# Start of the gate/up stage: product order, early weight loads held across a pool change, preparation lead, and placement of the spare raw tiles

A Trainium2 kernel in Tile, reviewed for correctness before it was run.

## The reference

~~~python
import jax, jax.numpy as jnp
from jax import lax
import numpy as np
D_MODEL = 2048
BATCH = 1
SEQ = 512
DEPTH = 1
N_HEADS = 16
QK_NOPE_DIM = 128
QK_ROPE_DIM = 64
QK_HEAD_DIM = QK_NOPE_DIM + QK_ROPE_DIM
V_HEAD_DIM = 128
Q_LORA_RANK = 512
KV_LORA_RANK = 512
ROPE_THETA = 10000.0
Q_BLOCK = 128
POOL_WINDOWS = (2, 4, 8, 16)
POOL_GROUPS = 4
POOL_GROUP_DIM = D_MODEL // 8
POOL_WIDTH = POOL_GROUPS * POOL_GROUP_DIM
N_BRANCHES = 2
D_FF = (8 * D_MODEL + 3 * 256 - 1) // (3 * 256) * 256
EPS = 1e-6
IN_SPLITS = (Q_LORA_RANK, KV_LORA_RANK, QK_ROPE_DIM, POOL_WIDTH, N_BRANCHES * D_MODEL)
D_IN = sum(IN_SPLITS)
kernel_name = "hybrid_pool_mla_gated_block"
def rmsnorm(x, g):
    x32 = x.astype(jnp.float32)
    inv = lax.rsqrt(jnp.mean(x32 * x32, axis=-1, keepdims=True) + EPS)
    return (x32 * inv).astype(x.dtype) * g
def apply_rope(t, positions):
    half = QK_ROPE_DIM // 2
    inv_freq = ROPE_THETA ** (-jnp.arange(half, dtype=jnp.float32) / half)
    ang = positions.astype(jnp.float32)[..., None] * inv_freq
    cos = jnp.cos(ang)[:, :, None, :]
    sin = jnp.sin(ang)[:, :, None, :]
    t32 = t.astype(jnp.float32)
    t1, t2 = t32[..., :half], t32[..., half:]
    out = jnp.concatenate([t1 * cos - t2 * sin, t2 * cos + t1 * sin], axis=-1)
    return out.astype(t.dtype)
def causal_multiscale_pool(u):
    B, S, _ = u.shape
    ug = u.reshape(B, S, POOL_GROUPS, POOL_GROUP_DIM)
    cs = jnp.cumsum(ug.astype(jnp.float32), axis=1)
    cs = jnp.pad(cs, ((0, 0), (1, 0), (0, 0), (0, 0)))
    t = jnp.arange(S)
    outs = []
    for g, w in enumerate(POOL_WINDOWS):
        cs_g = cs[:, :, g]
        lo = jnp.maximum(t + 1 - w, 0)
        window_sum = cs_g[:, t + 1] - cs_g[:, lo]
        count = (t + 1 - lo).astype(jnp.float32)
        outs.append(window_sum / count[None, :, None] - ug[:, :, g].astype(jnp.float32))
    return jnp.stack(outs, axis=2).astype(u.dtype)
def causal_block_attention(q, k, v):
    B, S, H, Dq = q.shape
    nb = S // Q_BLOCK
    qb = q.reshape(B, nb, Q_BLOCK, H, Dq).transpose(1, 0, 2, 3, 4)
    kpos = jnp.arange(S)
    scale = QK_HEAD_DIM ** -0.5
    def one_block(args):
        i, qi = args
        s = jnp.einsum('bqhd,bkhd->bhqk', qi, k, preferred_element_type=jnp.float32) * scale
        qpos = i * Q_BLOCK + jnp.arange(Q_BLOCK)
        mask = kpos[None, :] <= qpos[:, None]
        s = jnp.where(mask[None, None], s, -jnp.inf)
        p = jax.nn.softmax(s, axis=-1).astype(v.dtype)
        return jnp.einsum('bhqk,bkhd->bqhd', p, v)
    out = lax.map(one_block, (jnp.arange(nb), qb))
    return out.transpose(1, 0, 2, 3, 4).reshape(B, S, H, v.shape[-1])
def setup_inputs(seed: int = 0) -> dict:
    key = jax.random.key(seed)
    ks = jax.random.split(key, 24)
    def w(k, shape, fan_in):
        return jax.random.normal(k, shape, jnp.float32) * fan_in ** -0.5
    def gain(k, shape):
        return 1.0 + 0.02 * jax.random.normal(k, shape, jnp.float32)
    L = DEPTH
    return {
        "x": jax.random.normal(ks[0], (BATCH, SEQ, D_MODEL), jnp.float32),
        "positions": jnp.broadcast_to(jnp.arange(SEQ, dtype=jnp.int32), (BATCH, SEQ)),
        "attn_norm_g": gain(ks[1], (L, D_MODEL)),
        "w_in": w(ks[2], (L, D_MODEL, D_IN), D_MODEL),
        "b_gate": 0.02 * jax.random.normal(ks[3], (L, N_BRANCHES * D_MODEL), jnp.float32),
        "q_a_norm_g": gain(ks[4], (L, Q_LORA_RANK)),
        "w_q_b": w(ks[5], (L, Q_LORA_RANK, N_HEADS * QK_HEAD_DIM), Q_LORA_RANK),
        "kv_a_norm_g": gain(ks[6], (L, KV_LORA_RANK)),
        "w_kv_b": w(ks[7], (L, KV_LORA_RANK, N_HEADS * (QK_NOPE_DIM + V_HEAD_DIM)), KV_LORA_RANK),
        "q_norm_g": gain(ks[8], (L, QK_HEAD_DIM)),
        "k_norm_g": gain(ks[9], (L, QK_HEAD_DIM)),
        "w_attn_o": w(ks[10], (L, N_HEADS * V_HEAD_DIM, D_MODEL), N_HEADS * V_HEAD_DIM),
        "w_pool_grp": w(ks[11], (L, POOL_GROUPS, POOL_GROUP_DIM, POOL_GROUP_DIM), POOL_GROUP_DIM),
        "pool_scale": gain(ks[12], (L, POOL_GROUPS, POOL_GROUP_DIM)),
        "w_pool_o": w(ks[13], (L, POOL_WIDTH, D_MODEL), POOL_WIDTH),
        "w_out": w(ks[14], (L, D_MODEL, D_MODEL), D_MODEL),
        "ffn_norm_g": gain(ks[15], (L, D_MODEL)),
        "w_ffn_gate": w(ks[16], (L, D_MODEL, D_FF), D_MODEL),
        "w_ffn_up": w(ks[17], (L, D_MODEL, D_FF), D_MODEL),
        "w_ffn_down": w(ks[18], (L, D_FF, D_MODEL), D_FF),
    }
def reference(x, positions, attn_norm_g, w_in, b_gate, q_a_norm_g, w_q_b, kv_a_norm_g, w_kv_b,
              q_norm_g, k_norm_g, w_attn_o, w_pool_grp, pool_scale, w_pool_o, w_out,
              ffn_norm_g, w_ffn_gate, w_ffn_up, w_ffn_down):
    B, S, _ = x.shape
    offsets = list(np.cumsum(IN_SPLITS)[:-1])
    for l in range(DEPTH):
        h = rmsnorm(x, attn_norm_g[l])
        proj = h @ w_in[l]
        c_q, c_kv, k_rope, u_pool, gate_logits = jnp.split(proj, offsets, axis=-1)
        gates = jax.nn.sigmoid(gate_logits + b_gate[l])
        g_pool, g_attn = gates[..., :D_MODEL], gates[..., D_MODEL:]
        pooled = causal_multiscale_pool(u_pool)
        pooled = jnp.einsum('bsgc,gcd->bsgd', pooled, w_pool_grp[l]) * pool_scale[l]
        y_pool = pooled.reshape(B, S, POOL_WIDTH) @ w_pool_o[l]
        q = (rmsnorm(c_q, q_a_norm_g[l]) @ w_q_b[l]).reshape(B, S, N_HEADS, QK_HEAD_DIM)
        kv = (rmsnorm(c_kv, kv_a_norm_g[l]) @ w_kv_b[l]).reshape(B, S, N_HEADS, QK_NOPE_DIM + V_HEAD_DIM)
        k_nope, v = kv[..., :QK_NOPE_DIM], kv[..., QK_NOPE_DIM:]
        k_rope_h = jnp.broadcast_to(k_rope[:, :, None, :], (B, S, N_HEADS, QK_ROPE_DIM))
        k = jnp.concatenate([k_nope, k_rope_h], axis=-1)
        q = rmsnorm(q, q_norm_g[l])
        k = rmsnorm(k, k_norm_g[l])
        q = jnp.concatenate([q[..., :QK_NOPE_DIM], apply_rope(q[..., QK_NOPE_DIM:], positions)], axis=-1)
        k = jnp.concatenate([k[..., :QK_NOPE_DIM], apply_rope(k[..., QK_NOPE_DIM:], positions)], axis=-1)
        attn = causal_block_attention(q, k, v)
        y_attn = attn.reshape(B, S, N_HEADS * V_HEAD_DIM) @ w_attn_o[l]
        mixed = g_pool * y_pool + g_attn * y_attn
        x = x + mixed @ w_out[l]
        h2 = rmsnorm(x, ffn_norm_g[l])
        x = x + (jax.nn.silu(h2 @ w_ffn_gate[l]) * (h2 @ w_ffn_up[l])) @ w_ffn_down[l]
    return x
_drawn_inputs = setup_inputs
def setup_inputs(seed=0):
    import zlib
    import numpy as np
    out = dict(_drawn_inputs(seed))
    spreads = {}
    factors = {'attn_norm_g': 5.137,
     'b_gate': 8.0,
     'q_a_norm_g': 23.265,
     'kv_a_norm_g': 23.655,
     'q_norm_g': 21.419,
     'k_norm_g': 22.076,
     'pool_scale': 16.274,
     'ffn_norm_g': 14.948}
    for name, (base, spread) in spreads.items():
        noise = np.random.default_rng([zlib.crc32(name.encode()), seed]).standard_normal(out[name].shape)
        drawn = base * np.exp(spread * noise) if base else spread * noise
        out[name] = __import__('jax').numpy.asarray(drawn.astype(out[name].dtype))
    for name, factor in factors.items():
        out[name] = (out[name] * factor).astype(out[name].dtype)
    return out
~~~

## The kernel before

This version passed the check below.

Parts that the change does not touch are left out, as marked.

~~~python
import math
from contextlib import ExitStack
import concourse.bass as bass
import concourse.tile as tile
from concourse import mybir
from concourse._compat import with_exitstack
F32 = mybir.dt.float32
F32R = mybir.dt.float32r
I32 = mybir.dt.int32
AF = mybir.ActivationFunctionType
ALU = mybir.AluOpType
AX = mybir.AxisListType
S = 512
NT = S // 128
D = 2048
KT = D // 128
NH = 16
NPAIR = NH // 2
D_FF = 5632
FT = D_FF // 128
HT = FT // 2
EPS = 1e-6
QK = 192
NEG = -1.0e36
WINDOWS = (2, 4, 8, 16)
V_G1, V_GQA, V_GKVA, V_BG, V_PS, V_G2, V_GQ, V_GK = 0, 16, 20, 24, 56, 64, 80, 81
N_VEC = 82
RAW_BUFS, WSP_BUFS = 3, 5
WS_BUFS = 4
WARM = 8
FILLS = (2, 1, 2, 1, 2, 1, 1, 6)
class Unit:
    def __init__(self, ap, n, piece):
        self.ap, self.n = ap, n
        self.pieces = [Piece(self, o, piece) for o in range(0, n, piece)]
        self.ready = False
class Piece:
    def __init__(self, unit, off, n):
        self.unit, self.off, self.n = unit, off, n
        self.first, self.last = None, -1
# ... lines 41 to 45 left out
class Step:
    def __init__(self, run, i):
        self.run, self.first, self.last, self.unit = run, i, -1, None
class Program:
    def __init__(self):
        self.items, self.pieces, self.before, self.after = [], [], {}, {}
    def item(self, run, pieces=(), post=(), pre=()):
# ... lines 53 to 64 left out
        for d, f in pre:
            self.before.setdefault(max(0, i - d), []).append(f)
    def emit(self, load, split, start):
        units = list(dict.fromkeys(p.unit for p in self.pieces if p.unit))
        place = {u: n for n, u in enumerate(units)}
# ... lines 70 to 95 left out
def hybrid_block(ctx, tc, xT, pos, wcq, wckv, wkr, wu, wgp0, wgp, wga, wga3, wgrp, wpo, wq, wkv, wao, wo,
                 wg, wup, wdp, wds, vec, rgain, ident_d, mask_d, freq_d, cnt_d, out):
    nc = tc.nc
    act, dve, pool, pe = nc.scalar, nc.vector, nc.gpsimd, nc.tensor
    ctx.enter_context(tc.manual_schedule(engines={mybir.EngineType.PE}))
    const = ctx.enter_context(tc.tile_pool(name="const", bufs=1))
    slots = ctx.enter_context(tc.tile_pool(name="slots", bufs=36))
    dram = ctx.enter_context(tc.tile_pool(name="dram", bufs=1, space=bass.MemoryType.DRAM))
    psum = ctx.enter_context(tc.tile_pool(name="psum", bufs=2, space=bass.MemoryType.PSUM))
    phase = ExitStack()
    keep_ctx = ExitStack()
    keep = keep_ctx.enter_context(tc.tile_pool(name="keep", bufs=1))
    stage = phase.enter_context(tc.tile_pool(name="stage", bufs=1))
    work = phase.enter_context(tc.tile_pool(name="work", bufs=1))
    SETS = ("aacc", "bbcd")
    BANKS = {"a": 2, "b": 2, "c": 3, "d": 1}
    def slot(dt=F32, name="s"):
        return slots.tile([128, 2, 512], dt, name=name, tag="s")
    def ps(tag):
        return psum.tile([128, 512], F32, name="ps" + tag, tag=tag, bufs=BANKS[tag])
    def tmp(w=512):
        return work.tile([128, 528], F32, name="tmp", tag="tmp", bufs=6)[:, :w]
    def pair_tile():
        return work.tile([128, 256], F32, name="pt", tag="pt", bufs=2)
    def rope_tile():
        return work.tile([128, NT, 128], F32, name="rt", tag="rt", bufs=2)
    ntag = [0]
    def small(shape, bufs=1, tag=None):
        if tag is None:
            ntag[0] += 1
            tag = f"k{ntag[0]}"
        return const.tile(shape, F32, name=tag, tag=tag, bufs=bufs)
    def split(hi, lo, src, scale=None):
        if scale is None:
            act.copy(out=hi, in_=src)
            dve.tensor_tensor(out=lo, in0=src, in1=hi.bitcast(F32), op=ALU.subtract)
        else:
            act.activation(out=hi, in_=src, func=AF.Copy, scale=scale)
            dve.scalar_tensor_tensor(out=lo, in0=src, scalar=scale, in1=hi.bitcast(F32),
                                     op0=ALU.mult, op1=ALU.subtract)
    def load_unit(u):
        if u.ready:
            return
        u.raw = stage.tile([128, 1024], F32, name="raw", tag="raw", bufs=RAW_BUFS)
        r = u.raw[:, :u.n]
        nc.sync.dma_start(r, u.ap.rearrange("p a n -> p (a n)"))
    def split_piece(p):
        if p.unit.ready:
            return
        p.t = stage.tile([128, 2, 512], F32R, name="wsp", tag="wsp", bufs=WSP_BUFS)
        raw = p.unit.raw[:, p.off:p.off + p.n]
        if p.beside:
            v = p.t.rearrange("p a (n d) -> p (a n) d", d=128)
            split(v[:, :, 0:64], v[:, :, 64:128], raw.rearrange("p (n d) -> p n d", d=64))
        else:
            split(p.t[:, 0, :p.n], p.t[:, 1, :p.n], raw)
    def mm3(o, w_h, w_l, a_h, a_l, start, stop, onto=False):
        for w, a, first, last in ((w_h, a_h, start, False), (w_h, a_l, False, False), (w_l, a_h, False, stop)):
            pe.matmul(o, w, a, start=first, stop=last, skip_group_check=onto)
    prog = Program()
    def gemm(units, rhs, tags, post, pre=(), hooks=None, nm=4, last=False, ahead=None, tail=None):
        acc = []
        units = [u if isinstance(u, Unit) else Unit(u, u.shape[1] * nm * 128, nm * 128) for u in units]
        pieces = [p for u in units for p in u.pieces]
        nk = len(pieces)
        tail = tail or (3 if last else 1)
        def step(ks, ms):
            def run():
                if ks[0] == 0 and not acc:
                    acc.extend(ps(t) for t in tags[:nm])
                for m in ms:
                    c = slice(m * 128, (m + 1) * 128)
# ... lines 168 to 172 left out
        for k in range(nk - tail):
            if hooks and k in hooks:
                hooks[k]()
            prog.item(step([k], range(nm)), ([lambda k=k: ahead(k)] if ahead else []) + [pieces[k]], (), pre(k) if callable(pre) else pre if k == 0 else ())
        ks = list(range(nk - tail, nk))
        lead = pre(nk - 1) if callable(pre) else ()
        if last:
            for m in range(nm):
                prog.item(step(ks, [m]), [pieces[k] for k in ks], [(0, lambda m=m: post(acc, m))], lead)
        else:
            prog.item(step(ks, range(nm)), ([lambda: ahead(nk - 1)] if ahead else []) + [pieces[k] for k in ks],
                      [(0, lambda: [post(acc, m) for m in range(nm)])], lead)
    def column(units, rhs, tag, post, pre=()):
        acc = []
        units = [Unit(u, 1024, 512) for u in units]
        pieces = [p for u in units for p in u.pieces]
        nk = 4 * len(pieces)
        def step(j):
            def run():
                if j == 0:
                    acc.append(ps(tag))
                for b in range(4):
                    k = 4 * j + b
# ... lines 196 to 199 left out
            return run
        n = len(pieces)
        return [lambda j=j: prog.item(step(j), [pieces[j]], [(0, lambda: post(acc[0]))] if j == n - 1 else (),
                                      pre if j == 0 else ()) for j in range(n)]
# ... lines 204 to 210 left out
    posi = const.tile([128, NT], I32, name="posi")
# ... lines 212 to 217 left out
    def vcol(i):
        return vecs[:, i:i + 1]
    def rsqrt(o, in_):
        pool.tensor_tensor(out=o, in0=in_, in1=mhalf[:, :o.free_size()], op=ALU.pow)
    def token_sums(o, acc, tag):
        box = []
        def run():
            box.append(ps(tag))
            for t in range(NT):
                pe.matmul(box[0][:, 2 * t:2 * t + 2], acc[:, t * 128:(t + 1) * 128], ones[:, 0:2],
# ... lines 228 to 231 left out
    def token_bc(o, v, tag, make=None):
        dg = [None]
        def prepare():
            dg[0] = make() if make else tmp()
            for t in range(NT):
                dve.tensor_scalar(out=dg[0][:, t * 128:(t + 1) * 128], in0=ident, scalar1=v[:, t:t + 1],
                                  scalar2=None, op0=ALU.mult)
        def run():
            p = ps(tag)
            pe.matmul(p, ones, dg[0], start=True, stop=True)
            dve.tensor_copy(o, p)
        return prepare, run
    def mean_square(s, n):
        dve.tensor_scalar(out=s, in0=s, scalar1=1.0 / n, scalar2=EPS, op0=ALU.mult, op1=ALU.add)
    def square_sum(acc, src, first):
# ... lines 247 to 252 left out
    HK = KT // 2
    LO, HI = slice(0, 256), slice(256, 512)
    class Run:
        def __init__(self):
            self.loads, self.steps, self.extra = [], [], {}
        def macro(self, m):
            n = len(self.loads)
            self.loads.extend((m, x) for x in LOADS)
            for i in m.order:
                self.steps.append((m, i, n + NEED[i]))
        def plain(self, m):
            for u in range(m.nu):
                self.loads.append((m, u))
                self.steps.append((m, u, len(self.loads)))
        def spread(self, first, count, work):
            for n, f in enumerate(work):
                self.extra.setdefault(first + n * count // len(work), []).append(f)
        def load_to(self, n):
            while self.nload < min(len(self.loads), n):
                m, x = self.loads[self.nload]
                m.load(x)
                self.nload += 1
        def emit(self, lead, nload=0, nprep=0):
            self.nload = nload
            for n, (m, i, _) in enumerate(self.steps):
                while nprep < min(len(self.steps), n + min(lead, n + 1) + 1):
                    mm, ii, need = self.steps[nprep]
                    self.load_to(need + 3)
                    mm.prepare(ii)
                    nprep += 1
                m.product(i)
                late, deferred[:] = deferred[:], []
                m.post(i)
                for f in self.extra.get(n, []) + late:
                    f()
            for f in deferred:
                f()
            deferred.clear()
    T = {}
    class Operands:
        def __init__(self, key, j, top, bot, temp, skip=()):
            self.skip = skip
            self.T, self.j, self.t, self.b, self.temp = T.setdefault(key, {}), j, top, bot, temp
        def difference(self):
            self.d = self.temp("d")
            dve.tensor_tensor(out=self.d[:, :, LO], in0=self.t[:, :, HI], in1=self.t[:, :, LO], op=ALU.subtract)
        def sums(self):
            t, b, d = self.t, self.b, self.d
            dve.tensor_tensor(out=d[:, :, HI], in0=b[:, :, HI], in1=d[:, :, LO], op=ALU.subtract)
            dve.tensor_tensor(out=d[:, :, LO], in0=t[:, :, HI], in1=b[:, :, HI], op=ALU.subtract)
            dve.tensor_tensor(out=b[:, :, LO], in0=b[:, :, LO], in1=d[:, :, HI], op=ALU.subtract)
        def part(self, i):
            x, c = {1: (self.t, LO), 5: (self.d, LO), 2: (self.b, LO),
                    6: (self.d, HI), 7: (self.d, LO), 3: (self.b, HI), 4: (self.b, LO)}[i]
            r = slot(F32R, "T")
            split(r[:, :, LO], r[:, :, HI], x[:, :, c])
            self.T[i, self.j] = r
        def steps(self):
            return [self.difference] + [lambda i=i: self.part(i) for i in (1, 5, 2) if i not in self.skip] + [self.sums] + \
                [lambda i=i: self.part(i) for i in (6, 7, 3, 4) if i not in self.skip]
    def slot_temp(name):
        return slot(F32, name)
    ORDER, FIRST = (1, 5, 6, 2, 7, 3, 4), (1, 5, 2, 6, 7, 3, 4)
    LOADS = ("11", "s1", "12", "s3", "22")
    NEED = {1: 1, 5: 2, 6: 2, 2: 3, 7: 4, 3: 4, 4: 5}
    depth, nraw = [WS_BUFS], [0]
    def raw_tile(spare=False):
        nraw[0] += 1
        if spare:
            return fast[0].tile([128, 1024], F32, name="spare", tag="spare", bufs=2)
        if depth[0] < WS_BUFS and nraw[0] % 7 >= 4:
            return fast[0].tile([128, 1024], F32, name="raw", tag="raw", bufs=3)
        return slot(F32, "raw").rearrange("p a n -> p (a n)")
    acts = {}
    def load_acts(dst, f):
        pool.dma_start(dst, F_d[f])
    def load_act(f):
        r = acts[f] = slot(F32R, "ff")
        load_acts(r[:, 1, :].bitcast(F32), f)
    def split_act(f):
        r = acts[f]
        split(r[:, 0, :], r[:, 1, :], r[:, 1, :].bitcast(F32))
    deferred = []
    class Macro:
        def __init__(self, key, blocks, first=False, early=(), spare=()):
            self.key, self.blocks, self.early, self.spare = key, blocks, early, spare
            self.order = FIRST if first else ORDER
            self.raw, self.s, self.ps = {}, {}, {}
        def load(self, name):
            r = raw_tile(name in self.spare)
            def part(b, a):
                return self.blocks(b, a).rearrange("p a n -> p (a n)")
            first, second = {"s1": ((2, 1), (2, 2)), "s3": ((1, 1), (2, 1))}.get(name) or ((int(name[0]), int(name[1])), None)
            nc.sync.dma_start(r, part(*first))
            if second:
                pool.dma_start(r, part(*second), accum_op=ALU.add)
            self.raw[name] = r
        def prepare(self, i):
            raw = self.raw
            if i == 6:
                dve.tensor_tensor(out=raw["11"], in0=raw["s1"], in1=raw["11"], op=ALU.add)
            elif i == 3:
                dve.tensor_tensor(out=raw["12"], in0=raw["12"], in1=raw["11"], op=ALU.add)
            src = raw[{1: "11", 6: "11", 2: "12", 7: "s3", 5: "s1", 4: "22", 3: "12"}[i]]
            self.s[i] = split_unit(src, i in self.early)
        def operand(self, i, k):
            return T[self.key][i, k // 2][:, k % 2, :].rearrange("p (a n) -> p a n", a=2)
        def product(self, i):
            first = i in (1, 5)
            if first:
                self.ps[i] = ps("a" if i == 1 else "d")
            o = self.ps[{2: 1, 7: 6, 4: 6}.get(i, i)]
            h, l = self.s[i]
            t = [self.operand(i, k) for k in range(HK)]
# ... lines 367 to 371 left out
                          skip_group_check=not first)
        def fold(self, o, bank):
            u = fast[0].tile([128, 256], F32, name="u", tag="u", bufs=2)
            act.copy(out=u, in_=bank[:, HI])
            dve.tensor_tensor(out=o, in0=bank[:, LO], in1=u, op=ALU.add)
        def post(self, i):
            if i == 1:
                self.ps[6] = ps("b")
                act.activation(out=self.ps[6], in_=self.ps[1], func=AF.Copy, scale=-1.0)
            elif i == 5:
                self.p5 = fast[0].tile([128, 512], F32, name="p5", tag="p5", bufs=1)
                act.copy(out=self.p5, in_=self.ps[5])
            elif i == 6:
                self.ps[3] = ps("c")
                act.activation(out=self.ps[3], in_=self.ps[6], func=AF.Copy, scale=-1.0)
            elif i == 2:
                self.gu = fast[0].tile([128, 2, 512], F32, name="gu", tag="gu", bufs=2)
                self.fold(self.gu[:, 0, LO], self.ps[1])
            elif i == 7:
                self.w = wide("w")
                dve.tensor_tensor(out=self.w[:, 1, :], in0=self.ps[6], in1=self.p5, op=ALU.add)
            elif i == 3:
                w = self.w
                dve.tensor_tensor(out=w[:, 0, :], in0=self.ps[3], in1=self.p5, op=ALU.subtract)
                dve.tensor_tensor(out=self.gu[:, :, HI], in0=w[:, :, LO], in1=w[:, :, HI], op=ALU.add)
            else:
                self.fold(self.gu[:, 1, LO], self.ps[6])
            self.done(i, self.gu if i in (2, 3, 4) else None)
    fast = [None]
    def wide(name):
        return fast[0].tile([128, 2, 512], F32, name=name, tag="w", bufs=1)
    def split_unit(src, early=False):
        if early:
            h, l = (slot(F32R, "ws0").rearrange("p a n -> p (a n)") for _ in range(2))
        else:
            r = fast[0].tile([128, 2, 1024], F32R, name="ws", tag="ws", bufs=depth[0])
            h, l = r[:, 0, :], r[:, 1, :]
        split(h, l, src)
        return h, l
    class Gates(Macro):
        def __init__(self, half, w, m, m0):
            super().__init__("h", lambda b, a: w[m + b - 1, a - 1])
            self.half, self.m, self.m0 = half, m, m + m0
        def operand(self, i, k):
            if i <= 3:
                return hT[k + (HK if i > 1 else 0)][:, :, HI if i == 3 else LO]
            return super().operand(i, k)
        def done(self, i, g):
            for a in {3: (0,), 4: (1,)}.get(i, ()):
                m = self.m0 + a
                dve.tensor_tensor(out=g[:, a, :], in0=g[:, a, :], in1=inv_bc, op=ALU.mult)
                def last(a=a, m=m):
                    act.activation(out=g[:, a, :], in_=g[:, a, :], func=AF.Sigmoid, bias=vcol(V_BG + 16 * self.half + m))
                    nc.sync.dma_start(G_d[self.half][m], g[:, a, :])
                deferred.append(last)
    class GateUp(Macro):
        def __init__(self, f):
            super().__init__("x", lambda b, a: (wg, wup)[b - 1][f, a - 1], f == 0, (1, 5) if f == 0 else (), ("12", "s3") if f == 0 else ())
            self.f = f
        def done(self, i, g):
            if i == 3:
                dve.tensor_tensor(out=g[:, 0, :], in0=g[:, 0, :], in1=inv2_bc, op=ALU.mult)
            elif i == 4:
                act.activation(out=g[:, 0, :], in_=g[:, 0, :], func=AF.Silu)
                def last():
                    dve.tensor_tensor(out=g[:, 1, :], in0=g[:, 0, :], in1=g[:, 1, :], op=ALU.mult)
                    nc.sync.dma_start(F_d[self.f], g[:, 1, :])
                deferred.append(last)
    class Down(Macro):
        def __init__(self, key, w, j, last):
            super().__init__(key, lambda b, a: w[2 * j + b - 1, a - 1], j == 0)
            self.j, self.last = j, last
        def done(self, i, g):
            if i == 1 and self.last:
                self.x = raw_tile(True).rearrange("p (a n) -> p a n", a=2)
                nc.sync.dma_start(self.x, X2_d[2 * self.j:2 * self.j + 2].rearrange("a p n -> p a n"))
            for a, c in {2: ((0, LO),), 3: ((0, HI), (1, HI)), 4: ((1, LO),)}.get(i, ()):
                dve.tensor_tensor(out=g[:, a, c], in0=g[:, a, c], in1=inv2_bc[:, c], op=ALU.mult)
                if self.last:
                    dve.tensor_tensor(out=g[:, a, c], in0=g[:, a, c], in1=self.x[:, a, c], op=ALU.add)
            k = 2 * self.j
            if i == 4 and not self.last:
                deferred.append(lambda: pool.dma_start(X2_d[k:k + 2].rearrange("a p n -> p a n"), g, accum_op=ALU.add))
            elif i == 4:
                nc.sync.dma_start(out[k + 1], g[:, 1, :])
            elif i == 3 and self.last:
                nc.sync.dma_start(out[k], g[:, 0, :])
    class Plain:
        def __init__(self, w, j, f0, nu, tags):
            self.w, self.j, self.f0, self.nu, self.tags = w, j, f0, nu, tags
            self.raw, self.s, self.acc = {}, {}, []
        def load(self, u):
            r = raw_tile()
            nc.sync.dma_start(r, self.w[self.j, u].rearrange("p a n -> p (a n)"))
            self.raw[u] = r
        def prepare(self, u):
            self.s[u] = split_unit(self.raw[u])
        def product(self, u):
            if not u:
                self.acc = [ps(t) for t in self.tags]
            h, l = self.s[u]
            for k in (2 * u, 2 * u + 1):
# ... lines 474 to 477 left out
        def post(self, u):
            if u < self.nu - 1:
                return
            for a in range(2):
                o = fast[0].tile([128, 2, 512], F32, name="gu", tag="gu", bufs=2)
# ... lines 483 to 504 left out
    LR_d = dram.tile([16, 128, 2, 512], F32, name="LR_d")
# ... lines 506 to 525 left out
    def x_factor():
        run, post = token_sums(t4, xacc, "b")
        def after():
            post()
            mean_square(t4, D)
            rsqrt(invx, t4)
            dve.tensor_tensor(out=invx2, in0=invx, in1=invx, op=ALU.mult)
        prog.item(run, (), [(0, after)])
    bc_prepare, bc_run = token_bc(inv_bc, invx, "b")
    def low_rank_factor(s, ssq, tag):
        run, post = token_sums(s, ssq, tag)
        r = small([128, NT])
        def after():
            post()
            dve.tensor_tensor(out=s, in0=s, in1=invx2, op=ALU.mult)
            mean_square(s, 512)
            rsqrt(r, s)
            dve.tensor_tensor(out=s, in0=r, in1=invx, op=ALU.mult)
        prog.item(run, (), [(0, after)])
    def start(load_next):
        act.copy(out=mhalf[:, 0:1], in_=mhalf[:, 0:1])
        pw = ps("b")
        for _ in range(WARM):
            pe.matmul(pw[:, 0:128], ones, ones, start=True, stop=True)
# ... lines 550 to 559 left out
    gemm([wcq[0, 0][:, 0:1], wcq[0, 0][:, 1:2]] + units_of(wcq, 0, 8)[1:], h_of, SETS[0],
         low_rank_post(cq, lrsq[:, 0, :], V_GQA), ahead=make_h,
         hooks={k: (lambda k=k: prog.item(lambda: square_sum(xacc, xk[k - 1], k == 1))) for k in range(1, KT - 1)})
    prog.item(lambda: [square_sum(xacc, xk[k], False) for k in (KT - 2, KT - 1)])
    kr0 = slot()[:, 0, 0:256].rearrange("p (t d) -> p t d", d=64)
# ... lines 565 to 569 left out
    def kr_transpose():
        p = ps("b")
        for t in range(NT):
            pe.transpose(p[:, t * 128:(t + 1) * 128], krT[0][:, t * 128:(t + 1) * 128], ident)
# ... lines 574 to 580 left out
    def pool_post(g2):
        def post(acc, m):
# ... lines 583 to 590 left out
            for m, u in enumerate(us):
                g, j = 2 * g2 + m // 2, m % 2
                a = u
                step = 1
                while step < WINDOWS[g]:
                    b = tmp(528)
                    dve.memset(b[:, 0:16], 0.0)
# ... lines 598 to 601 left out
                dve.scalar_tensor_tensor(out=pl[:, 16:], in0=a[:, 32:528], scalar=1.0 / WINDOWS[g],
                                         in1=u[:, 32:528], op0=ALU.mult, op1=ALU.subtract)
                dve.tensor_tensor(out=pl[:, 0:16], in0=a[:, 16:32], in1=cnt[:, g, :], op=ALU.mult)
                dve.tensor_tensor(out=pl[:, 0:16], in0=pl[:, 0:16], in1=u[:, 16:32], op=ALU.subtract)
                s2 = slot(F32R, "pl")
                split(s2[:, 0, :], s2[:, 1, :], pl)
# ... lines 608 to 617 left out
    for p in kr_pieces:
        p.beside = True
    def kr_step(j):
        def run():
            if j == 0:
                kr_acc.append(ps("a"))
            o = kr_acc[0]
            for b in range(8):
# ... lines 626 to 663 left out
    G_d = [dram.tile([KT, 128, 512], F32, name=f"G{i}_d") for i in range(2)]
    P_d = dram.tile([KT, 128, 512], F32, name="P_d")
    A_d = dram.tile([KT, 128, 512], F32, name="A_d")
    def gate_post(half, j):
        def post(acc, m):
            g = tmp()
# ... lines 670 to 673 left out
    tabq, tabk_ = keep.tile([128, NT, 128], F32, name="tabq", tag="tabq", bufs=1), []
    posf = small([128, NT])
    kr = keep.tile([128, NT, 64], F32, name="kr", tag="kr", bufs=1)
# ... lines 677 to 787 left out
    class Pair:
        def __init__(self, p):
            self.p = p
            self.wq = [x for u in range(2) for x in Unit(wq[p, u], 768, 384).pieces]
# ... lines 792 to 840 left out
    def rope_item(P, c):
# ... lines 842 to 847 left out
        def post():
# ... lines 849 to 857 left out
            else:
                P.KR = r
                P.KL = work.tile([128, 512], F32R, name="kl", tag="kl", bufs=2)
# ... lines 861 to 985 left out
    def with_factor(f):
# ... lines 987 to 989 left out
        return run
    hooks[3] = with_factor(hooks[3])
    hooks[7] = then(hooks[7], norm_terms)
    gates = [Gates(half, w, m, m0) for half, w, m0 in ((0, wgp, 4), (1, wga, 0)) for m in range(0, 12, 2)]
    gates[0].early = (1,)
    nraw[0], depth[0] = 1, 3
    def first_gate():
        gates[0].load("11")
        gates[0].load("s1")
        gates[0].prepare(1)
    hooks[14] = then(hooks[14], first_gate)
    gemm(units_of(wgp0, 0, 8), h_of, SETS[1], gate_post(0, 0), hooks=hooks)
    prog.emit(load_unit, split_piece, start)
    phase.close()
    phase = ExitStack()
    fast[0] = phase.enter_context(tc.tile_pool(name="fastg", bufs=1, reuse_waits="tile"))
    E = mybir.EngineType
    phase.enter_context(tc.manual_schedule(engines={E.PE, E.Activation, E.DVE}))
    run = Run()
    for g in gates:
        run.macro(g)
    units3 = [Unit(u, 1024, 512) for u in units_of(wga3, 0, 8)]
    def ready_load(u):
        u.raw = slot(F32, "raw3").rearrange("p a n -> p (a n)")
        nc.sync.dma_start(u.raw, u.ap.rearrange("p a n -> p (a n)"))
    def ready_split(p):
        p.t = slot(F32R, "wsp3")
        split(p.t[:, 0, :], p.t[:, 1, :], p.unit.raw[:, p.off:p.off + p.n])
        p.unit.ready = True
    n = len(run.steps)
    run.extra.update({n - 6: [lambda: [ready_load(u) for u in units3[:2]]], n - 5: [lambda: fetch_back(cq)],
                      n - 4: [lambda: ready_split(units3[0].pieces[0])], n - 3: [lambda: ready_split(units3[0].pieces[1])],
                      n - 2: [lambda: [ready_split(p) for p in units3[1].pieces]]})
    run.emit(2, 2, 1)
    phase.close()
    phase = ExitStack()
    stage = phase.enter_context(tc.tile_pool(name="stage1", bufs=1, reuse_waits="tile"))
    work = phase.enter_context(tc.tile_pool(name="work1", bufs=1, reuse_waits="tile"))
    depth[0] = WS_BUFS
    prog = Program()
    junk[:] = []
# ... lines 1031 to 1046 left out
    def restart(load_next):
        load_next()
        load_next()
        junk.append(tmp())
    hooks = {3 + i: (lambda fs=fs: run_all(fs)) for i, fs in enumerate(head_items)}
    hooks[1] = lambda: prog.item(lambda: fetch_back(ckv))
    head_items[6].append(lambda: prog.item(lambda: fetch_back(zs)))
    gemm(units3, h_of, SETS[1], gate_post(1, 3), hooks=hooks)
    ROUND = ("V1 S00 S02 q0 S01 T00 q1 S03 rq0 rq1 q2 q3 S10 rq2 T02 T01 f k0 T03 rq3 S11 k1 "
             "S12 rk0 V0 rk1 k2 Rq S13 T10 T11 k3 v0 T12 f T13 v1 rk2 v2 Rk f rk3 f v3").split()
    nfill = [0]
    def fill_step():
        if nfill[0] < len(fill):
            fill[nfill[0]]()
            nfill[0] += 1
    cur, prev = P0, None
    for p in range(NPAIR):
        nxt = Pair(p + 1) if p + 1 < NPAIR else None
        left = 2 * FILLS[p]
        for tok in ROUND:
            if tok == "V1":
                if prev is not None:
                    pv_item(prev, 1)
            elif tok[0] == "S":
                s_item(cur, int(tok[1]), int(tok[2]))
            elif tok[0] == "T":
                tp_item(cur, int(tok[1]), int(tok[2]))
            elif tok == "V0":
                pv_item(cur, 0)
            elif tok[0] == "R":
                if nxt is not None:
                    rope_item(nxt, "qk".index(tok[1]))
            elif tok == "f" or nxt is None:
                if left and not tok.startswith("r"):
                    fill_step()
                    left -= 1
            elif tok[0] == "q":
                q_item(nxt, int(tok[1]))
            elif tok[0] == "k":
                k_item(nxt, int(tok[1]))
            elif tok[0] == "v":
                v_item(nxt, int(tok[1]))
            elif tok[1] == "q":
                tr_item(nxt, int(tok[2]), nxt.tq, 0)
            else:
                tr_item(nxt, int(tok[2]), nxt.tk, 1)
        prev, cur = cur, nxt
    while nfill[0] < len(fill):
        fill_step()
    pv_item(prev, 1)
# ... lines 1097 to 1100 left out
    def make_a(k):
        if k % 2 == 0:
            for kk in range(0 if k == 0 else k // 2 + 3, min(k // 2 + 4, 8)):
                load_a(kk)
        s2 = slot(F32R, "aT")
# ... lines 1106 to 1130 left out
    X2_d = dram.tile([KT, 128, 512], F32, name="X2_d")
    F_d = dram.tile([FT, 128, 512], F32, name="F_d")
    xacc2 = [None]
    macros = [GateUp(f) for f in range(FT)]
    rest = []
    for j in range(4):
        x2 = {}
# ... lines 1138 to 1145 left out
        def post(acc, m, j=j, x2=x2, tiles=tiles, later=later):
            xm, xs = x2[m // 2][:, m % 2, :], tmp()
            dve.tensor_tensor(out=xs, in0=acc[m], in1=xm, op=ALU.add)
            dve.tensor_scalar(out=xm, in0=xs, scalar1=vcol(V_G2 + tiles[m]), scalar2=None, op0=ALU.mult)
            pool.dma_start(X2_d[tiles[m]], xs)
            if j < 3:
                square_sum(xacc2[0], xs, j == 0 and m == 0)
                if m == 3:
                    later.extend(Operands("x", j, x2[0], x2[1], slot_temp).steps())
                return
            if m == 0:
                later.append(Operands("x", j, x2[0], x2[1], slot_temp))
            o = later[0]
            if m == 1:
                o.difference()
                o.part(1)
                o.part(5)
            if m == 3:
                o.part(2)
                o.sums()
                rest.extend(lambda i=i: o.part(i) for i in (6, 7, 3, 4))
            square_sum(xacc2[0], xs, False)
        def hook(steps, n):
            def run():
                for f in steps[:n]:
                    f()
                del steps[:n]
            return lambda: prog.item(run)
        hooks = {}
        if j:
            hooks = {k: hook(before, 2) for k in (range(2, 14, 2) if j < 3 else range(4, 9))}
        if j == 3:
            hooks[9] = lambda: prog.item(lambda: macros[0].load("11"))
            hooks[10] = lambda: prog.item(lambda: [macros[0].load("s1"), macros[0].prepare(1)])
            hooks[11] = lambda: prog.item(lambda: macros[0].prepare(5))
        before = later
        gemm(units_of(wo, j, 8), lambda k: mixT[k], SETS[j % 2], post, pre=[(0, fetch)], hooks=hooks, last=j == 3, tail=4 if j == 3 else None)
    inv2_bc = small([128, 512], tag="bc")
    inv2, t42 = small([128, NT]), small([128, NT])
    prog.emit(load_unit, split_piece, restart)
    phase.close()
    keep_ctx.close()
    phase = ExitStack()
    fast[0] = phase.enter_context(tc.tile_pool(name="fast", bufs=1, reuse_waits="tile"))
    phase.enter_context(tc.manual_schedule(engines={E.PE, E.Activation, E.DVE}))
    sums_run, sums_post = token_sums(t42, xacc2[0], "a")
    bc2_prepare, bc2_run = token_bc(inv2_bc, inv2, "a", lambda: fast[0].tile([128, 512], F32, name="dg", tag="gu", bufs=2))
    def operand_work(key, f0):
        os = [Operands(key, j, None, None, wide) for j in range(4)]
        def fetch(j):
            o = os[j]
            o.t, o.b = slot(F32, "t"), slot(F32, "b")
            for a in range(2):
                load_acts(o.t[:, a, :], f0 + 2 * j + a)
                load_acts(o.b[:, a, :], f0 + 8 + 2 * j + a)
        r = []
        for j, o in enumerate(os):
            w = o.steps()
            if j < 3:
                w.insert(5, lambda j=j: fetch(j + 1))
            r += w
        return [lambda: fetch(0)], r
    run = Run()
    for m in macros:
        run.macro(m)
    run.extra.update({0: [rest[0]], 1: rest[1:], 2: [sums_run, sums_post, lambda: mean_square(t42, D), lambda: rsqrt(inv2, t42)],
                  3: [bc2_prepare], 4: [bc2_run]})
    for c in range(2):
        f0 = HT * c
        n = len(run.steps)
        run.spread(n - 6, 2, [lambda f=f: load_act(f) for f in range(f0, f0 + 6)])
        run.spread(n - 3, 4, [lambda f=f: split_act(f) for f in range(f0, f0 + 6)])
        for j in range(4):
            run.plain(Plain(wdp[c], j, f0, 3, SETS[j % 2]))
        ahead, work = operand_work(c, f0 + 6)
        run.spread(n - 1, 1, ahead)
        run.spread(n + 1, 11, work)
        for j in range(8):
            run.macro(Down(c, wds[c], j, c == 1))
    run.emit(3, 2, 2)
    phase.close()
def _turns(k):
    from fractions import Fraction
    pi = Fraction(314159265358979323846264338327950288419716939937510582097494459, 10 ** 62)
    f = Fraction(2) ** k / (2 * pi)
    f -= round(f)
    a = Fraction(round(f * 2 ** 12), 2 ** 12)
    b = Fraction(round((f - a) * 2 ** 24), 2 ** 24)
    return float(a), float(b), float(f - a - b)
def kernel(x, positions, attn_norm_g, w_in, b_gate, q_a_norm_g, w_q_b, kv_a_norm_g, w_kv_b,
           q_norm_g, k_norm_g, w_attn_o, w_pool_grp, pool_scale, w_pool_o, w_out,
           ffn_norm_g, w_ffn_gate, w_ffn_up, w_ffn_down):
    import numpy as np
    import concourse.bacc as _bacc
    from concourse.bass_utils import run_bass_kernel_spmd as _run
    def tiled(w, n=512):
        k, m = w.shape
        return np.ascontiguousarray(w.reshape(k // 256, 2, 128, m // n, n).transpose(3, 0, 2, 1, 4))
# ... lines 1244 to 1283 left out
    for name, a in ins.items():
        arrays["in_" + name] = a
        args.append(nc.dram_tensor("in_" + name, a.shape, mybir.dt.from_np(a.dtype), kind="ExternalInput").ap())
    out = nc.dram_tensor("out_0", (KT, 128, 512), F32, kind="ExternalOutput").ap()
# ... lines 1288 to 1293 left out
~~~

## The change

The change shortens the gap between the output projection and the first seven-product macro of the FFN. Two more weight blocks, "12" and "s3", are fetched while the previous gemm still runs, into that stage's raw buffers. The late operand splits, the token sums and the broadcast of the second norm factor are then spread one per step over the first four products. The first macro runs product 3 before 7, so the post step now combines the two halves in whichever order they arrive. The spare raw tiles get a pool of their own, opened ahead of `fast`.

~~~diff
--- before.py
+++ after.py
@@ -274,9 +274,9 @@
                 self.nload += 1
         def emit(self, lead, nload=0, nprep=0):
             self.nload = nload
             for n, (m, i, _) in enumerate(self.steps):
-                while nprep < min(len(self.steps), n + min(lead, n + 1) + 1):
+                while nprep < min(len(self.steps), n + (2 if n < 4 else lead) + 1):
                     mm, ii, need = self.steps[nprep]
                     self.load_to(need + 3)
                     mm.prepare(ii)
                     nprep += 1
@@ -311,16 +311,18 @@
             return [self.difference] + [lambda i=i: self.part(i) for i in (1, 5, 2) if i not in self.skip] + [self.sums] + \
                 [lambda i=i: self.part(i) for i in (6, 7, 3, 4) if i not in self.skip]
     def slot_temp(name):
         return slot(F32, name)
-    ORDER, FIRST = (1, 5, 6, 2, 7, 3, 4), (1, 5, 2, 6, 7, 3, 4)
+    ORDER, FIRST = (1, 5, 6, 2, 7, 3, 4), (1, 5, 2, 6, 3, 7, 4)
     LOADS = ("11", "s1", "12", "s3", "22")
     NEED = {1: 1, 5: 2, 6: 2, 2: 3, 7: 4, 3: 4, 4: 5}
-    depth, nraw = [WS_BUFS], [0]
+    depth, nraw, beside = [WS_BUFS], [0], [None]
     def raw_tile(spare=False):
         nraw[0] += 1
         if spare:
-            return fast[0].tile([128, 1024], F32, name="spare", tag="spare", bufs=2)
+            if beside[0] is None:
+                return stage.tile([128, 1024], F32, name="raw", tag="raw", bufs=RAW_BUFS)
+            return beside[0].tile([128, 1024], F32, name="spare", tag="spare", bufs=2)
         if depth[0] < WS_BUFS and nraw[0] % 7 >= 4:
             return fast[0].tile([128, 1024], F32, name="raw", tag="raw", bufs=3)
         return slot(F32, "raw").rearrange("p a n -> p (a n)")
     acts = {}
@@ -336,9 +338,9 @@
     class Macro:
         def __init__(self, key, blocks, first=False, early=(), spare=()):
             self.key, self.blocks, self.early, self.spare = key, blocks, early, spare
             self.order = FIRST if first else ORDER
-            self.raw, self.s, self.ps = {}, {}, {}
+            self.raw, self.s, self.ps, self.w = {}, {}, {}, None
         def load(self, name):
             r = raw_tile(name in self.spare)
             def part(b, a):
                 return self.blocks(b, a).rearrange("p a n -> p (a n)")
@@ -386,14 +388,20 @@
                 act.activation(out=self.ps[3], in_=self.ps[6], func=AF.Copy, scale=-1.0)
             elif i == 2:
                 self.gu = fast[0].tile([128, 2, 512], F32, name="gu", tag="gu", bufs=2)
                 self.fold(self.gu[:, 0, LO], self.ps[1])
-            elif i == 7:
-                self.w = wide("w")
-                dve.tensor_tensor(out=self.w[:, 1, :], in0=self.ps[6], in1=self.p5, op=ALU.add)
-            elif i == 3:
+            elif i in (7, 3):
+                half = self.w is None
+                if half:
+                    self.w = wide("w")
                 w = self.w
-                dve.tensor_tensor(out=w[:, 0, :], in0=self.ps[3], in1=self.p5, op=ALU.subtract)
+                if i == 7:
+                    dve.tensor_tensor(out=w[:, 1, :], in0=self.ps[6], in1=self.p5, op=ALU.add)
+                else:
+                    dve.tensor_tensor(out=w[:, 0, :], in0=self.ps[3], in1=self.p5, op=ALU.subtract)
+                if half:
+                    return
+                i = 3
                 dve.tensor_tensor(out=self.gu[:, :, HI], in0=w[:, :, LO], in1=w[:, :, HI], op=ALU.add)
             else:
                 self.fold(self.gu[:, 1, LO], self.ps[6])
             self.done(i, self.gu if i in (2, 3, 4) else None)
@@ -438,9 +446,9 @@
                     nc.sync.dma_start(F_d[self.f], g[:, 1, :])
                 deferred.append(last)
     class Down(Macro):
         def __init__(self, key, w, j, last):
-            super().__init__(key, lambda b, a: w[2 * j + b - 1, a - 1], j == 0)
+            super().__init__(key, lambda b, a: w[2 * j + b - 1, a - 1])
             self.j, self.last = j, last
         def done(self, i, g):
             if i == 1 and self.last:
                 self.x = raw_tile(True).rearrange("p (a n) -> p a n", a=2)
@@ -1162,9 +1170,9 @@
                 o.part(5)
             if m == 3:
                 o.part(2)
                 o.sums()
-                rest.extend(lambda i=i: o.part(i) for i in (6, 7, 3, 4))
+                rest.extend(lambda i=i: o.part(i) for i in (6, 3, 7, 4))
             square_sum(xacc2[0], xs, False)
         def hook(steps, n):
             def run():
                 for f in steps[:n]:
@@ -1176,17 +1184,18 @@
             hooks = {k: hook(before, 2) for k in (range(2, 14, 2) if j < 3 else range(4, 9))}
         if j == 3:
             hooks[9] = lambda: prog.item(lambda: macros[0].load("11"))
             hooks[10] = lambda: prog.item(lambda: [macros[0].load("s1"), macros[0].prepare(1)])
-            hooks[11] = lambda: prog.item(lambda: macros[0].prepare(5))
+            hooks[11] = lambda: prog.item(lambda: [macros[0].prepare(5), macros[0].load("12"), macros[0].load("s3")])
         before = later
         gemm(units_of(wo, j, 8), lambda k: mixT[k], SETS[j % 2], post, pre=[(0, fetch)], hooks=hooks, last=j == 3, tail=4 if j == 3 else None)
     inv2_bc = small([128, 512], tag="bc")
     inv2, t42 = small([128, NT]), small([128, NT])
     prog.emit(load_unit, split_piece, restart)
     phase.close()
     keep_ctx.close()
     phase = ExitStack()
+    beside[0] = phase.enter_context(tc.tile_pool(name="beside", bufs=1, reuse_waits="tile"))
     fast[0] = phase.enter_context(tc.tile_pool(name="fast", bufs=1, reuse_waits="tile"))
     phase.enter_context(tc.manual_schedule(engines={E.PE, E.Activation, E.DVE}))
     sums_run, sums_post = token_sums(t42, xacc2[0], "a")
     bc2_prepare, bc2_run = token_bc(inv2_bc, inv2, "a", lambda: fast[0].tile([128, 512], F32, name="dg", tag="gu", bufs=2))
@@ -1207,10 +1216,10 @@
         return [lambda: fetch(0)], r
     run = Run()
     for m in macros:
         run.macro(m)
-    run.extra.update({0: [rest[0]], 1: rest[1:], 2: [sums_run, sums_post, lambda: mean_square(t42, D), lambda: rsqrt(inv2, t42)],
-                  3: [bc2_prepare], 4: [bc2_run]})
+    run.extra.update({0: [rest[0]], 1: [rest[1], sums_run, sums_post, lambda: mean_square(t42, D), lambda: rsqrt(inv2, t42)],
+                  2: [rest[2], bc2_prepare], 3: [bc2_run, rest[3]]})
     for c in range(2):
         f0 = HT * c
         n = len(run.steps)
         run.spread(n - 6, 2, [lambda f=f: load_act(f) for f in range(f0, f0 + 6)])
@@ -1221,9 +1230,9 @@
         run.spread(n - 1, 1, ahead)
         run.spread(n + 1, 11, work)
         for j in range(8):
             run.macro(Down(c, wds[c], j, c == 1))
-    run.emit(3, 2, 2)
+    run.emit(3, 4, 2)
     phase.close()
 def _turns(k):
     from fractions import Fraction
     pi = Fraction(314159265358979323846264338327950288419716939937510582097494459, 10 ** 62)
~~~

## The check

The check is the build for the chip, then a run in the instruction-level simulator with its race detector on. The run must end, and the outputs must be finite and agree with the reference within bounds. The ways it can end:

A. it passes
B. a data race: two accesses to the same memory (SBUF, PSUM or DRAM) that nothing orders, a PSUM bank conflict among them
C. a semaphore race: a wait that different increments can meet, or an increment or clear that is not ordered with a wait and can change what the wait sees
D. deadlock or hang: instructions wait on each other for ever, whether the build finds the cycle, the simulator stops, or the run times out
E. NaN or inf turns up in an output or on the way
F. wrong values: finite, but they differ from the reference by more than the check allows
G. a read of memory that was never written or still holds another tile's data, or an access out of bounds
H. the build refuses the kernel: no space, an operand or instruction that the hardware rules do not allow, or a check of the builder such as low-precision accumulation
I. the chip stops the program with an error

## The review, before the run

**Tiles that outlive their pool (least trust).** `load("12")` and `load("s3")` in `hooks[11]` run with `beside[0] is None`, so they take `stage.tile(... tag="raw", bufs=RAW_BUFS)` from stage1.
- The pool is closed by `phase.close()`. The tiles are read later: "12" by `prepare(2)` (n=0) and `prepare(3)` (n=2), "s3" by `prepare(7)` (n=3).
- `keep` lies below stage1. `tabq` and `kr` alone make it 3 KiB, and the rest is hidden. The raw slots therefore start at 3 KiB or more above the base and span 12 KiB.
- `beside` covers only the first 8 KiB. `ws`, the first tag of `fast`, follows with four slots of 8 KiB, so a held raw tile can lie under ws slot 0.
- If Tile forced the first `ws` tile into that slot, its write would wait for a release that `prepare(3)` or `prepare(7)` gives later in the fixed ScalarE and DVE order. That is a build deadlock.
- If Tile takes any free slot, three remain. The new lead needs at most three through n=3: {2}, {2,6}, {2,6,3}, {6,3,7}. The fourth is wanted at n=4, after "s3" has been read.
- `reuse_waits="tile"` points to waits per overlapping tile, not per pool. A builder check on use after close cannot be excluded from the text.

**Raw slots in stage1.** Two of three slots are held from k=11. If the last two wo units were still to load, they could pass through the third one after another. Nothing that splits them waits for "12" or "s3". Safe.

**The 36 slots.** At n=0 the visible holders are:
- T: 21+3 = 24
- b and d: 2 (t is free after `sums`)
- ws0: 4
- raw "11" and "s1": 2

That makes 32. The allocations are now "22", the next "11", then T6: 35. Even with one hidden holder this is 36. Product 1 frees two ws0 slots and depends on none of the new ones. After n=4 there are 28 T and at most six raw: 34. Safe.

**ws depth.** At n=4 the holders are 3, 7, 4 and the next macro's 1: four of four. The next one waits for product 3, already emitted. With lead 2, Gates changes only at n=0, where 5 and 6 take two of three. Safe.

**Load counter.** `run.emit(3, 4, 2)` matches 11, s1, 12, s3 loaded and products 1 and 5 prepared. Nothing is loaded twice or skipped.

**Order 1,5,2,6,3,7,4.**
- `prepare(2)` reads "12" before `prepare(3)` overwrites it. `prepare(6)` forms s1+11 before 3 uses it.
- Operands: T6 at step 0 for product at 3, T3 at 1 for 4, T7 at 2 for 5, T4 at 3 for 6. All are recorded in time.
- Post: 3 writes `w[:, 0]` and returns; 7 writes `w[:, 1]`, sets `i = 3`, and combines. In ORDER the roles swap. The skipped `done(7)` was empty in every subclass, and `self.w` is None for each new macro.

**PSUM.** Products 6 and 3 add onto data that ScalarE wrote, so the written-bits must be set, as the Trainium skill's PSUM page states. The allocation order in "b" and "c" is unchanged from the passing version. The token sums touch only "a", where product 1 starts its own group. "a" has two banks: ps[1] lives until the fold at step 2, the sums take the other, and `bc2_run` at step 3 finds a free one.

**Norm factor.** `rsqrt` comes at step 1, the diagonal at 2 and the broadcast at 3. The first reader of `inv2_bc` is done(3) at step 5. `dg` is the second of two "gu" slots and is free before macro 1 takes a third. Safe.

**Down without FIRST.** Operand work ends at n+11 and macros start at n+12, so every T exists. ORDER prepares 6 earlier, frees "s1" sooner, and delays one load. `self.x` uses two `beside` slots. Safe.

**Space and numerics.** The 8 KiB of spares moved from `fast` to `beside`, so the total is the same. The arithmetic is the same sums.

The product order, counts and slots close. What stays open is Tile's treatment of the two held tiles.

A 0.47, B 0.05, C 0.01, D 0.27, E 0.01, F 0.03, G 0.07, H 0.08, I 0.01

Forecast: A.

## The result

The version deadlocked.

~~~text
DeadlockException: Deadlock detected!
  line 1297, in kernel: with tile.TileContext(nc) as tc:
~~~

## The repair

A later version passed the same check. Against the failing version:

~~~diff
--- before.py
+++ after.py
@@ -110,22 +110,22 @@
     SETS = ("aacc", "bbcd")
     BANKS = {"a": 2, "b": 2, "c": 3, "d": 1}
     def slot(dt=F32, name="s"):
         return slots.tile([128, 2, 512], dt, name=name, tag="s")
     def ps(tag):
         return psum.tile([128, 512], F32, name="ps" + tag, tag=tag, bufs=BANKS[tag])
     def tmp(w=512):
         return work.tile([128, 528], F32, name="tmp", tag="tmp", bufs=6)[:, :w]
     def pair_tile():
-        return work.tile([128, 256], F32, name="pt", tag="pt", bufs=2)
+        return head_pool[0].tile([128, 256], F32, name="pt", tag="pt", bufs=2)
     def rope_tile():
-        return work.tile([128, NT, 128], F32, name="rt", tag="rt", bufs=2)
-    ntag = [0]
+        return head_pool[0].tile([128, NT, 128], F32, name="rt", tag="rt", bufs=2)
+    ntag, head_pool = [0], [None]
     def small(shape, bufs=1, tag=None):
         if tag is None:
             ntag[0] += 1
             tag = f"k{ntag[0]}"
         return const.tile(shape, F32, name=tag, tag=tag, bufs=bufs)
     def split(hi, lo, src, scale=None):
         if scale is None:
             act.copy(out=hi, in_=src)
             dve.tensor_tensor(out=lo, in0=src, in1=hi.bitcast(F32), op=ALU.subtract)
@@ -313,20 +313,18 @@
     def slot_temp(name):
         return slot(F32, name)
     ORDER, FIRST = (1, 5, 6, 2, 7, 3, 4), (1, 5, 2, 6, 3, 7, 4)
     LOADS = ("11", "s1", "12", "s3", "22")
     NEED = {1: 1, 5: 2, 6: 2, 2: 3, 7: 4, 3: 4, 4: 5}
     depth, nraw, beside = [WS_BUFS], [0], [None]
     def raw_tile(spare=False):
         nraw[0] += 1
         if spare:
-            if beside[0] is None:
-                return stage.tile([128, 1024], F32, name="raw", tag="raw", bufs=RAW_BUFS)
             return beside[0].tile([128, 1024], F32, name="spare", tag="spare", bufs=2)
         if depth[0] < WS_BUFS and nraw[0] % 7 >= 4:
             return fast[0].tile([128, 1024], F32, name="raw", tag="raw", bufs=3)
         return slot(F32, "raw").rearrange("p a n -> p (a n)")
     acts = {}
     def load_acts(dst, f):
         pool.dma_start(dst, F_d[f])
     def load_act(f):
         r = acts[f] = slot(F32R, "ff")
@@ -859,19 +857,19 @@
             r = slot(F32R, "R")
             act.copy(out=r[lo, 0, :], in_=b[lo])
             act.copy(out=r[hi, 1, :], in_=b[hi])
             if c == 0:
                 P.QR = r
                 dve.tensor_tensor(out=r[hi, 0, :], in0=b[lo], in1=r[lo, 0, :].bitcast(F32), op=ALU.subtract)
                 dve.tensor_tensor(out=r[lo, 1, :], in0=b[hi], in1=r[hi, 1, :].bitcast(F32), op=ALU.subtract)
             else:
                 P.KR = r
-                P.KL = work.tile([128, 512], F32R, name="kl", tag="kl", bufs=2)
+                P.KL = head_pool[0].tile([128, 512], F32R, name="kl", tag="kl", bufs=2)
                 dve.tensor_tensor(out=P.KL[lo], in0=b[lo], in1=r[lo, 0, :].bitcast(F32), op=ALU.subtract)
                 dve.tensor_tensor(out=P.KL[hi], in0=b[hi], in1=r[hi, 1, :].bitcast(F32), op=ALU.subtract)
                 act.copy(out=r[hi, 0, :], in_=b[lo])
                 act.copy(out=r[lo, 1, :], in_=b[hi])
         prog.item(run, (), [(0, post)])
     def k_item(P, t):
         tok = slice(t * 128, (t + 1) * 128)
         box = []
         def run():
@@ -1025,18 +1023,20 @@
         split(p.t[:, 0, :], p.t[:, 1, :], p.unit.raw[:, p.off:p.off + p.n])
         p.unit.ready = True
     n = len(run.steps)
     run.extra.update({n - 6: [lambda: [ready_load(u) for u in units3[:2]]], n - 5: [lambda: fetch_back(cq)],
                       n - 4: [lambda: ready_split(units3[0].pieces[0])], n - 3: [lambda: ready_split(units3[0].pieces[1])],
                       n - 2: [lambda: [ready_split(p) for p in units3[1].pieces]]})
     run.emit(2, 2, 1)
     phase.close()
     phase = ExitStack()
+    heads_ctx = ExitStack()
+    head_pool[0] = heads_ctx.enter_context(tc.tile_pool(name="heads", bufs=1, side="right", reuse_waits="tile"))
     stage = phase.enter_context(tc.tile_pool(name="stage1", bufs=1, reuse_waits="tile"))
     work = phase.enter_context(tc.tile_pool(name="work1", bufs=1, reuse_waits="tile"))
     depth[0] = WS_BUFS
     prog = Program()
     junk[:] = []
     P0 = Pair(0)
     head_items = []
     for t in range(4):
         head_items.append([lambda t=t: q_item(P0, t)])
@@ -1096,18 +1096,22 @@
                 v_item(nxt, int(tok[1]))
             elif tok[1] == "q":
                 tr_item(nxt, int(tok[2]), nxt.tq, 0)
             else:
                 tr_item(nxt, int(tok[2]), nxt.tk, 1)
         prev, cur = cur, nxt
     while nfill[0] < len(fill):
         fill_step()
     pv_item(prev, 1)
+    def change_pools():
+        heads_ctx.close()
+        beside[0] = ctx.enter_context(tc.tile_pool(name="beside", bufs=1, side="right", reuse_waits="tile"))
+    prog.item(change_pools)
     aT, a_raw = {}, {}
     def load_a(k):
         a_raw[k] = slot(F32, "ar")
         nc.sync.dma_start(a_raw[k], A_d[2 * k:2 * k + 2].rearrange("a p n -> p a n"))
     def make_a(k):
         if k % 2 == 0:
             for kk in range(0 if k == 0 else k // 2 + 3, min(k // 2 + 4, 8)):
                 load_a(kk)
         s2 = slot(F32R, "aT")
@@ -1188,19 +1192,18 @@
             hooks[11] = lambda: prog.item(lambda: [macros[0].prepare(5), macros[0].load("12"), macros[0].load("s3")])
         before = later
         gemm(units_of(wo, j, 8), lambda k: mixT[k], SETS[j % 2], post, pre=[(0, fetch)], hooks=hooks, last=j == 3, tail=4 if j == 3 else None)
     inv2_bc = small([128, 512], tag="bc")
     inv2, t42 = small([128, NT]), small([128, NT])
     prog.emit(load_unit, split_piece, restart)
     phase.close()
     keep_ctx.close()
     phase = ExitStack()
-    beside[0] = phase.enter_context(tc.tile_pool(name="beside", bufs=1, reuse_waits="tile"))
     fast[0] = phase.enter_context(tc.tile_pool(name="fast", bufs=1, reuse_waits="tile"))
     phase.enter_context(tc.manual_schedule(engines={E.PE, E.Activation, E.DVE}))
     sums_run, sums_post = token_sums(t42, xacc2[0], "a")
     bc2_prepare, bc2_run = token_bc(inv2_bc, inv2, "a", lambda: fast[0].tile([128, 512], F32, name="dg", tag="gu", bufs=2))
     def operand_work(key, f0):
         os = [Operands(key, j, None, None, wide) for j in range(4)]
         def fetch(j):
             o = os[j]
             o.t, o.b = slot(F32, "t"), slot(F32, "b")
~~~

## Which parts matter

Each of these was run through the same check:

- only the part of the repair at lines 1197 to 1197 (from `beside[0] = phase.enter_context(tc.tile_pool(name="beside", bufs=1, re`) of the failing version: was refused by the build ("AssertionError: assertion failed: !self.released /   line 285, in emit: m.post(i) /   line 407, in post: self.done(i, self.gu if i in (2, 3, 4) else None)")
- the repair without its part at lines 322 to 323 (from `if beside[0] is None:`) of the failing version: passed the check
- the repair without its part at lines 868 to 868 (from `P.KL = work.tile([128, 512], F32R, name="kl", tag="kl", bufs=2)`) of the failing version: was refused by the build ("ValueError: Not enough space for pool "beside" with 8 kb per partition, max_allocated=0 in MemoryType.SB. There was 6.59375 kb per partition left /   Pool allocated at kernel.py:1107 /   line 1301, in kernel: hybrid_block(tc, *args, out)")
- the repair without its part at lines 1197 to 1197 (from `beside[0] = phase.enter_context(tc.tile_pool(name="beside", bufs=1, re`) of the failing version: was refused by the build ("ValueError: Not enough space for pool "fast" with 48 kb per partition, max_allocated=0 in MemoryType.SB. There was 41.96875 kb per partition left /   Pool allocated at kernel.py:1202 /   line 1302, in kernel: hybrid_block(tc, *args, out)")

## Why

**The fault.** Two raw tiles are held across a pool change, and the pool opened over their bytes is first written before those tiles can be released.

Code order, earliest first:
1. `hooks[11]` of the last wo gemm runs `macros[0].load("12"), macros[0].load("s3")`. `beside[0]` is still None, so both take `stage.tile([128, 1024], F32, name="raw", tag="raw", bufs=RAW_BUFS)`, two of three 4 KiB slots.
2. `phase.close()` and `keep_ctx.close()` end stage1, work1 and keep while both tiles still have readers to come.
3. `beside` (8 KiB) and then `fast` (48 KiB) are opened over the freed space.
4. `run.emit(3, 4, 2)`, n=0: `prepare(2)` makes the first `ws` tile. Its `act.copy(out=hi, in_=src)` is the first write into `fast`, and its source is "12".
5. The last reader of "12" is `prepare(3)` at n=2. The reader of "s3" is `prepare(7)` at n=3.

**The layout.** The refusal without line 868 fixes the size of keep. The run that kept line 1197 left 41.97 KiB after two `beside` pools, so 57.97 KiB lie above the long-lived pools. With 32 (stage1), 16.375 (work1: tmp and kl) and 6.59 left, keep has 3 KiB, exactly tabq and kr.

If pools stack in opening order and tags in order of first use, the raw slots lie at 3–7, 7–11 and 11–15 KiB. `beside` covers 0–8, and `ws` slot 0 covers 8–16. Two of the three raw slots are held and only the first lies clear of `fast`, so at least one held tile lies under `ws` slot 0.

**The cycle.** The waiter is the `act.copy` of step 4. The holder is a tile from step 1. Its release comes after step 5, later in code than the waiter. ScalarE and VectorE run in fixed order (`manual_schedule(engines={E.PE, E.Activation, E.DVE})`), so nothing later can overtake.
- If "12" lies there and the first `ws` tile has to take that slot, the copy waits for a release that needs its own read.
- If "s3" lies there and that tile has to take the slot, it waits for `prepare(7)`, behind it on the same engine.

Were the wait on the whole closed pool instead of single tiles, the copy would still wait on "12". The trace completes; the cycle appears when the context at line 1297 exits.

**What removes it.** `change_pools` opens `beside` on the right side before the wo gemms and keeps it until the kernel ends. "12" and "s3" go there, and `fast` no longer covers them. That is a cure. The `heads` pool, with pt, rt and kl moved into it, makes room: when it closes, its 10 KiB give way to the 8 KiB of `beside`. Leaving kl in `work` was refused for space. By the same arithmetic rt (4 KiB) must move too, while pt (2 KiB) could have stayed and left 8.59 KiB (neither was run). Deleting the old `beside` line is needed as well, since keeping it leaves 41.97 KiB for the 48 KiB of `fast`.

Lines 322 to 323 do not matter: with them kept, the repair passed, because `beside[0]` is set before any spare load. Deleting only line 1197 leaves `beside[0]` None, so the later `raw_tile(True)` in `Down.done` calls `tile()` on a closed pool and stops on `!self.released`. That happens during the trace, so it says nothing of the deadlock.

The product order, lead, `rest` order, load counter and traffic in the 36 slots are the same in the passing repair, so they are not the cause by themselves.

**Not settled.** The message names no instruction. That the first `ws` tile takes slot 0 is inferred. A shortage of raw slots inside stage1, with two of three held and the emit code left out, would also vanish with the repair; no run separates the two.

## On a chip

The build stops, so there is no program to run. If the same waits were emitted, ScalarE would wait on a signal that cannot come before one of its own later instructions, and the Trainium skill's page on debugging hangs lists an unsatisfiable set of waits as a cause of hangs. Without the wait, the copy would overwrite a raw tile that is still to be read; that follows from the inferred layout.

## The review in hindsight

The review named the right place and wrote the cycle down: a `ws` write that waits for a release given later by `prepare(3)` or `prepare(7)`. It still chose A, with D at 0.27.

The step that the forecast rested on is "If Tile takes any free slot, three remain." It assumed that the allocator would avoid slot 0. No printed line supports that.

It also wrote that a held raw tile "can lie under ws slot 0". With keep at 3 KiB or more and raw first in stage1, the second and third raw slots both reach past the 8 KiB of `beside`. Two of three are held, so at least one must lie under `fast`. That count needed no run.

It did not ask which instruction writes `fast` first. It is the split in `prepare(2)`, and its source is "12" itself, so a wait on the closed pool as a whole would also have closed the cycle. That left the reading in which the allocator avoids occupied slots, and the forecast rested on it.

The doubt about a check on use after close is answered: the failing trace got through those reads, and the assertion in the part run came on a new `tile()` call.

## What to carry to other kernels

When a load is moved ahead of a pool's close, list every tile of that pool still to be read afterwards, and lay the next pool's slots over them in KiB. If a write into the new pool has to wait for a held tile's release and comes at or before that tile's last read in the same engine's fixed order, count it as a deadlock. Put tiles that cross the change into a pool that outlives both phases, and check its space while the earlier phase is still open.
